# A change to a kernel

A Trainium2 kernel in raw Bass. Each change is traced through the code before it is run; then its result is given, and at the end why.

## The inputs

From the reference program:

~~~python
D_MODEL = 1024
BATCH = 1
SEQ = 512
DEPTH = 1
Q_BLOCK = 128
EPS = 1e-6
MLA_HEADS = 8
MLA_Q_LORA = 384
MLA_KV_LORA = 256
MLA_NOPE = 128
MLA_ROPE = 64
MLA_V = 128
ROPE_BASE = 10000.0
DSA_HEADS = 8
DSA_HEAD_DIM = 128
IDX_HEADS = 8
IDX_DIM = 64
DSA_TOPK_MAX = 256
NSA_HEADS = 8
NSA_GROUPS = 2
NSA_HEAD_DIM = 128
CMP_STRIDE = 16
CMP_LEN = 2 * CMP_STRIDE
CMP_HIDDEN = 256
SEL_BLOCK = 64
SEL_COUNT = 16
WINDOW = 512
REL_BUCKETS = 32
REL_MAX_DIST = 128
REL_HEADS = DSA_HEADS + NSA_HEADS
MEM_LEN = 256
CROSS_HEADS = 4
CROSS_HEAD_DIM = D_MODEL // CROSS_HEADS
D_FF = 4 * D_MODEL
N_BRANCH = 3
BRANCH_WIDTH = D_MODEL
NORM_PRE_MIX, NORM_POST_MIX, NORM_PRE_CROSS, NORM_MEM, NORM_POST_CROSS, NORM_PRE_MLP, NORM_POST_MLP = 0, 1, 2, 3, 4, 5, 6
N_NORMS = 7
D_IN = sum(IN_WIDTHS)
kernel_name = 'hybrid_mla_dsa_nsa_gated_block'
_drawn_inputs = setup_inputs
def setup_inputs(seed: int = 0) -> dict:
    key = jax.random.key(seed)
    ks = jax.random.split(key, 20)
    f32 = jnp.float32
    def nrm(k, shape):
        return jax.random.normal(k, shape, f32)
    def w(k, shape, fan_in):
        return nrm(k, shape) * fan_in ** -0.5
    dk = NSA_HEAD_DIM
    return {
        'x': nrm(ks[0], (BATCH, SEQ, D_MODEL)),
        'mem': nrm(ks[1], (BATCH, MEM_LEN, D_MODEL)),
        'positions': jnp.tile(jnp.arange(SEQ, dtype=jnp.int32)[None, :], (BATCH, 1)),
        'rel_bias': 0.5 * nrm(ks[2], (REL_BUCKETS, REL_HEADS)),
        'norm_gains': 1.0 + 0.05 * nrm(ks[3], (DEPTH, N_NORMS, D_MODEL)),
        'w_in': w(ks[4], (DEPTH, D_MODEL, D_IN), D_MODEL),
        'mla_q_norm': 1.0 + 0.05 * nrm(ks[5], (DEPTH, MLA_Q_LORA)),
        'mla_kv_norm': 1.0 + 0.05 * nrm(ks[6], (DEPTH, MLA_KV_LORA)),
        'mla_w_uq': w(ks[7], (DEPTH, MLA_Q_LORA, MLA_HEADS * (MLA_NOPE + MLA_ROPE)), MLA_Q_LORA),
        'mla_w_ukv': w(ks[8], (DEPTH, MLA_KV_LORA, MLA_HEADS * (MLA_NOPE + MLA_V)), MLA_KV_LORA),
        'nsa_cmp_pos': 0.5 * nrm(ks[9], (DEPTH, 2, CMP_LEN, dk)),
        'nsa_cmp_w1': w(ks[10], (DEPTH, 2, CMP_LEN * dk, CMP_HIDDEN), CMP_LEN * dk),
        'nsa_cmp_w2': w(ks[11], (DEPTH, 2, CMP_HIDDEN, dk), CMP_HIDDEN),
        'w_branch': w(ks[12], (DEPTH, N_BRANCH, BRANCH_WIDTH, D_MODEL), BRANCH_WIDTH),
        'w_out': w(ks[13], (DEPTH, D_MODEL, D_MODEL), D_MODEL),
        'cross_wq': w(ks[14], (DEPTH, D_MODEL, D_MODEL), D_MODEL),
        'cross_wkv': w(ks[15], (DEPTH, D_MODEL, 2 * D_MODEL), D_MODEL),
        'cross_wo': w(ks[16], (DEPTH, D_MODEL, D_MODEL), D_MODEL),
        'mlp_w1': w(ks[17], (DEPTH, D_MODEL, D_FF), D_MODEL),
        'mlp_w2': w(ks[18], (DEPTH, D_FF, D_MODEL), D_FF),
    }
def setup_inputs(seed=0):
    import zlib
    import numpy as np
    out = dict(_drawn_inputs(seed))
    spreads = {}
    factors = {'mla_q_norm': 3.792, 'mla_kv_norm': 2.708}
    for name, (base, spread) in spreads.items():
        noise = np.random.default_rng([zlib.crc32(name.encode()), seed]).standard_normal(out[name].shape)
        drawn = base * np.exp(spread * noise) if base else spread * noise
        out[name] = __import__('jax').numpy.asarray(drawn.astype(out[name].dtype))
    for name, factor in factors.items():
        out[name] = (out[name] * factor).astype(out[name].dtype)
    return out
~~~

## The kernel

This version passes the check below. Parts that the changes do not touch are left out, as marked.

~~~python
from contextlib import ExitStack
import numpy as np
import concourse.bass as bass
import concourse.mybir as mybir
F32 = mybir.dt.float32
F32R = mybir.dt.float32r
I32 = mybir.dt.int32
ALU = mybir.AluOpType
ACT = mybir.ActivationFunctionType
AX = mybir.AxisListType.X
P = 128
T = 512
NT = T // P
D = 1024
KD = D // P
# ... lines 16 to 26 left out
SW = 256
# ... lines 28 to 34 left out
def shape_constants():
# ... lines 36 to 39 left out
    onehot = (bucket[None, :] == np.arange(32)[:, None]).astype(np.float32)
# ... lines 41 to 54 left out
def layer(nc, a, out):
# ... lines 56 to 60 left out
    def sem(name):
        return ctx.enter_context(nc.semaphore(name))
    with ctx:
        raw = [at(f"raw{i}", [P, KD, SW], 8 * i) for i in range(2)]
        wh = [at(f"weight_high{i}", [P, KD, SW], 16 + 8 * i, F32R) for i in range(2)]
        wl = [at(f"weight_low{i}", [P, KD, SW], 32 + 8 * i, F32R) for i in range(2)]
        hTH = at("hidden_high", [P, KD, T], 48, F32R)
        hTL = at("hidden_low", [P, KD, T], 64, F32R)
# ... lines 69 to 76 left out
        xN = at("x_rows", [P, NT, D], 96)
# ... lines 78 to 133 left out
        ident = at("ident", [P, P], 206)
        small = at("small", [P, 288], 206.5)
        gains = small[:, 0:61]
        posT = small[:, 61:125]
# ... lines 138 to 152 left out
        gainRows = at("gain_rows", [64, P], 128)
        posRows = at("pos_rows", [64, P], 128.5)
        tab = at("bias_table", [32, 16], 129)
        onehot = at("onehot", [32, T], 130)
        biasRow = at("bias_row", [16, T + P], 166)
        rowSquares = [small[:, 61 + 8 * j:69 + 8 * j] for j in range(3)]
        rowRoot = [small[:, 85 + 4 * j:89 + 4 * j] for j in range(3)]
        rowRstd = [small[:, 97 + 4 * j:101 + 4 * j] for j in range(3)]
        preRoot = [small[:, 109 + 8 * j:113 + 8 * j] for j in range(2)]
        preRstd = [small[:, 113 + 8 * j:117 + 8 * j] for j in range(2)]
# ... lines 163 to 169 stand in the diff
        TURNED = [PT, S[0]]
        ATT = [S[1], OT]
        def flat(tile):
            return tile[:, :, :].rearrange("p k c -> p (k c)")
        def strip_of(p, h, cols):
# ... lines 175 to 178 left out
        win = a["w_in"][0].rearrange("(k p) c -> p k c", p=P)
        def square_slab(w, c0, c1, k0=0):
            return [(w[:, k0:k0 + KD, c0:c1], lambda t: t[:, :, 0:c1 - c0])]
        def rows(name, *i):
            w = a[name][0]
            for j in i:
                w = w[j]
            return w.rearrange("(k p) c -> p k c", p=P)
        slabs, slab_at = [], {}
# ... lines 188 to 194 stand in the diff
                          (win[:, :, C_NG:C_NG + 24], lambda t: t[:, :, P + 8:P + 32])])
        slab(("krik",), [(win[:, :, C_LAT + DQ + DKV:C_LAT + DQ + DKV + ROPE], lambda t: t[:, :, 0:ROPE]),
                         (win[:, :, C_IK:C_IK + 64], lambda t: t[:, :, ROPE:P])])
        slab(("iq", 0), square_slab(win, C_IQ, C_IQ + 256))
        slab(("iq", 1), square_slab(win, C_IQ + 256, C_IQ + 512))
        for p in range(4):
            slab(("uq", p), [(rows("mla_w_uq")[:, :, p * 384:(p + 1) * 384], lambda t: wide(t, 3, 384))])
            slab(("ukv", p), [(rows("mla_w_ukv")[:, :, p * 512:(p + 1) * 512], lambda t: wide(t, 2, 512))])
        def merge_slabs(b, after=lambda name, n: None):
            for n in range(GROUPS):
                slab(("bg", b, n), square_slab(win, C_BG + b * D + n * SW, C_BG + b * D + (n + 1) * SW))
                after("bg", n)
                slab(("bp", b, n), square_slab(rows("w_branch", b), n * SW, (n + 1) * SW))
# ... lines 208 to 260 left out
        SLABS = len(slabs)
        landed, counts = [], [0, 0]
# ... lines 263 to 269 left out
        split_at = [s + 1 + sum(h <= s for h in halved) for s in range(SLABS)]
        def half_pieces(s, dst, src):
            return [(dst[:, k:k + KD // 2, :], src[:, k:k + KD // 2, :]) for k in (0, KD // 2)]
        def split_pieces(s, dst, src):
            if s == slab_at["lat", 2]:
                return [(dst[:, :, 0:P + 32], src[:, :, 0:P + 32])]
            if s == slab_at["krik",]:
                return [(dst[:, :, 0:P], src[:, :, 0:P])]
            if slab_at["uq", 0] <= s < slab_at["uq", 0] + 8 and (s - slab_at["uq", 0]) % 2 == 0:
                d = wide(dst, 3, 384)[:, :, 0:256].rearrange("p k (h c) -> p k h c", h=2)
                e = wide(dst, 3, 384)[:, :, 256:384].rearrange("p k (x h c) -> p k x h c", x=2, h=2)
                r = wide(src, 3, 384).rearrange("p k (h c) -> p k h c", c=192)
                return [(d, r[:, :, :, 0:128]), (e[:, :, 0], r[:, :, :, 128:160]), (e[:, :, 1], r[:, :, :, 160:192])]
            if slab_at["ukv", 0] <= s < slab_at["ukv", 0] + 8 and (s - slab_at["ukv", 0]) % 2 == 0:
                return [(wide(dst, 2, 512), wide(src, 2, 512))]
            return [(dst[:, :, :], src[:, :, :])]
        product_at, takers, ready_at, used_at = {}, [], {}, {}
        events = [0]
        def part(s):
            events[0] += 1
            used_at[s] = events[0]
        def product(name, taker, s=None):
            product_at[name] = len(takers)
# ... lines 293 to 302 stand in the diff
        product(("iq", 1), "V", slab_at["iq", 1])
        for i in range(3):
            product(("latT", i), "V")
        for p in range(4):
            product(("m1", p), "A", slab_at["uq", p])
            product(("m2", p), "V", slab_at["uq", p])
            product(("m3", p), "A", slab_at["ukv", p])
            product(("m4", p), "A", slab_at["ukv", p])
        def compress_part(i):
            part(slab_at["cw", *i])
            ready_at["hid", i[0]] = events[0]
        def compress_products(name, n):
            if n:
                compress_part(compress_step(name, n))
            elif name == "bp":
                product("kc", "A", slab_at["kc",])
                product("vc", "A", slab_at["vc",])
        def merge_products(b, after=lambda name, n: None):
# ... lines 321 to 371 left out
        taken_count = [takers[:i + 1].count(t) for i, t in enumerate(takers)]
# ... lines 373 to 385 left out
        loaded = [sem("slab_loaded0"), sem("slab_loaded1")]
        high_ready = sem("slab_high_ready")
        low_ready = sem("slab_low_ready")
        product_ready = sem("product_ready")
        taken = {"A": sem("product_taken_by_act"), "V": sem("product_taken_by_dve")}
        act_step = sem("act_step")
        dve_step = sem("dve_step")
        x_scaled = sem("x_rows_scaled")
        xsum_ready = sem("x_square_sums")
# ... lines 395 to 400 stand in the diff
        sine_ready = sem("sine_ready")
        latsum_ready = sem("latent_square_sums")
        lat_scaled = sem("latent_scaled")
        lat_high = sem("latent_high_ready")
        index_ready = sem("index_scores_ready")
# ... lines 406 to 470 left out
        scratch = nc.dram_tensor("bias_scratch", (16, T + P), F32, kind="Internal").ap()
        block = ctx.enter_context(nc.Block())
        def out_row(w):
            return w[0].rearrange("(t p) d -> p t d", p=P)
        @block.sync
# ... lines 476 to 494 stand in the diff
            for s in range(2, slab_at["cw", 0, 0]):
                load(s)
            sp.wait_ge(attended_taken, 16)
            sp.dma_start(cmpW2[:, :, :, :].rearrange("p n k d -> p (n k) d"),
                         a["nsa_cmp_w2"][0].rearrange("n (k p) d -> p (n k) d", p=P)).then_inc(cmp2_loaded, 16)
            sp.dma_start(late[:, :, :], a["c_late"]).then_inc(cmp2_loaded, 16)
            for s in range(slab_at["cw", 0, 0], SLABS):
                load(s)
            for t in range(NT):
                for n in (1, 0):
                    sp.wait_ge(out_ready, 2 * t + 2 - n)
                    sp.dma_start(out_row(out)[:, t, n * T:(n + 1) * T], XN[:, t, n * T:(n + 1) * T]).then_inc(out_written, 16)
            sp.wait_ge(out_written, 16 * 2 * NT)
        @block.tensor
        def _(pe):
            def free(g):
                if g >= 2:
                    pe.wait_ge(taken[takers[g - 2]], taken_count[g - 2])
            def slab_half(s, half):
                pe.wait_ge(low_ready, split_at[s] - (s in halved and half == 0))
# ... lines 515 to 519 left out
            def t_mode(s, dst, cols, chunks, act, wait_chunk=None, k0=0, k_all=None, w0=0):
# ... lines 521 to 532 left out
            def n_mode(s, dst, cols, chunks, act, tiles=NT, k0=0, wait_tile=None):
                high, low = wh[s % 2], wl[s % 2]
                slab_half(s, 0)
                for t in range(tiles):
                    if wait_tile:
                        wait_tile(t)
                    for k in range(chunks):
                        if s in halved and t == 0 and k == KD // 2:
                            slab_half(s, 1)
                        mm = blocks3(dst(t), (act[0][:, k0 + k, t * P:(t + 1) * P], act[1][:, k0 + k, t * P:(t + 1) * P]),
                                     (cols(high, k), cols(low, k)), k == 0, k == chunks - 1)
                return mm
            def two(g):
                return [G[g % 2][:, 0, :], G[g % 2][:, 1, :]]
            def pair_cols(c0=0, c1=P):
                return [lambda t, k: t[:, k, c0:c0 + P], lambda t, k: t[:, k, c1:c1 + P]]
            def tokens_out(g):
                v = G[g % 2][:, :, :].rearrange("p b (t c) -> p (b t) c", c=SW)
                return lambda t: v[:, t, :]
            hT = (hTH, hTL)
# ... lines 553 to 577 stand in the diff
            n_mode(s, lambda t: v(t)[:, 0:P + 32], lambda t, k: t[:, k, 0:P + 32], KD, hT).then_inc(product_ready, 1)
            g = product_at["krik"]
            free(g)
            t_mode(slab_at["krik",], two(g)[0:1], both[0:1], KD, hT).then_inc(product_ready, 1)
            for i in range(2):
                g = product_at["iq", i]
                free(g)
                t_mode(slab_at["iq", i], two(g), both, KD, hT).then_inc(product_ready, 1)
            pe.wait_ge(lat_scaled, NT)
            for i in range(3):
                g = product_at["latT", i]
                free(g)
                for b in range(2 if i < 2 else 1):
                    for t in range(NT):
                        c = (2 * i + b) * P
                        mm = pe.transpose(G[g % 2][:, b, t * P:(t + 1) * P], latN[:, t, c:c + P], ident[:, :])
# ... lines 594 to 599 stand in the diff
                    if n >= 2:
                        pe.wait_ge(index_taken, n - 1)
                    pe.matmul(S[n % 2][:, 0:(i + 1) * P], iqT[:, h // 2, i * P:(i + 1) * P],
                              ikT[h % 2][:, 0:(i + 1) * P], start=True, stop=True).then_inc(index_ready, 1)
                    n += 1
            pe.wait_ge(index_taken, INDEX_TILES)
            def score_tile(n, terms, cols):
                if n >= 3:
                    pe.wait_ge(score_taken, n - 2)
                for j, (q, k) in enumerate(terms):
# ... lines 610 to 650 left out
            lat = (latH, latL)
# ... lines 652 to 656 left out
            def mla_v(p):
# ... lines 658 to 661 left out
                n_mode(s, lambda t: v[:, t, :, :],
                       lambda t, k: wide(t, 2, 512)[:, k, :].rearrange("p (h c) -> p h c", c=256)[:, :, P:2 * P],
                       2, (latH[:, 3:5, :], latL[:, 3:5, :])).then_inc(product_ready, 1)
            for p in range(4):
# ... lines 666 to 668 left out
                if p == 0:
                    pe.wait_ge(taken["V"], taken_count[product_at["latT", 2]])
                t_mode(s, two(g), [uq_cols(0), uq_cols(128)], 3, lat).then_inc(product_ready, 1)
                g = product_at["m2", p]
                free(g)
                t_mode(s, two(g)[0:1], [uq_cols(256)], 3, lat).then_inc(product_ready, 1)
# ... lines 675 to 679 left out
                t_mode(s, two(g), [lambda t, k: wide(t, 2, 512)[:, k, 0:P], lambda t, k: wide(t, 2, 512)[:, k, 256:384]],
                       2, (latH[:, 3:5, :], latL[:, 3:5, :]), ahead(begin, 2) if p else None).then_inc(product_ready, 1)
# ... lines 682 to 685 left out
                pe.wait_ge(taken["V"], taken_count[product_at["m2", p]])
                pe.wait_ge(taken["A"], taken_count[product_at["m3", p]])
# ... lines 688 to 696 left out
            pe.wait_ge(taken["A"], taken_count[product_at["m4", 3]])
            def merge(b, last_values, after=lambda name, n: None):
                begin, finish = last_values
                for n in range(GROUPS):
                    g = product_at["bg", b, n]
                    free(g)
                    t_mode(slab_at["bg", b, n], two(g), both, KD, hT, None if n else ahead(begin, KD)).then_inc(product_ready, 1)
# ... lines 704 to 708 left out
                    t_mode(slab_at["bp", b, n], two(g), both, KD, (oTH, oTL),
                           lambda k: pe.wait_ge(attended_taken, 8 * b + k + 1)).then_inc(product_ready, 1)
# ... lines 711 to 715 left out
            def dsa_v(p):
                g = product_at["dv", p]
                free(g)
                n_mode(slab_at["dv", p], tokens_out(g), all_cols, KD, hT).then_inc(product_ready, 1)
            for p in range(4):
                if p:
                    begin, finish = dsa_values(p - 1)
                for name in ("dq", "dk"):
                    g = product_at[name, p]
                    free(g)
                    t_mode(slab_at[name, p], two(g), both, KD, hT,
                           ahead(begin, KD) if p and name == "dk" else None).then_inc(product_ready, 1)
# ... lines 728 to 731 left out
                pe.wait_ge(taken["A"], taken_count[product_at["dq", p]])
                pe.wait_ge(taken["V"], taken_count[product_at["dk", p]])
# ... lines 734 to 740 left out
            pe.wait_ge(taken["A"], taken_count[product_at["dv", 3]])
            def hidden_rows(kv, c):
# ... lines 743 to 752 left out
                mm.then_inc(product_ready, 1)
            def compress_rows(name, n):
                if n:
                    hidden_rows(*compress_step(name, n))
                elif name == "bp":
                    for part_of in ("kc", "vc"):
                        g = product_at[part_of]
                        free(g)
                        t_mode(slab_at[part_of,], two(g), both, KD, hT).then_inc(product_ready, 1)
            merge(1, dsa_values(3), compress_rows)
            def turn_hidden():
# ... lines 764 to 771 left out
                mm.then_inc(product_ready, 1)
            def compress():
# ... lines 774 to 776 left out
                pe.wait_ge(taken["V"], taken_count[product_at["hidT"]])
# ... lines 778 to 783 left out
                mm.then_inc(product_ready, 1)
# ... lines 785 to 793 left out
            def features(name, i, at_chunk=None):
                g = product_at[name, i]
                free(g)
                t_mode(slab_at[name, i], two(g), both, KD, hT, at_chunk).then_inc(product_ready, 1)
            def nsa_v(r):
                g = product_at["vv", r]
                free(g)
                n_mode(slab_at["vv", r], tokens_out(g), all_cols, KD, hT,
                       wait_tile=None if r else lambda t: turn_hidden() if t == NT - 1 else None).then_inc(product_ready, 1)
# ... lines 803 to 810 left out
            for p in range(4):
# ... lines 812 to 820 left out
                pe.wait_ge(taken["A"], taken_count[product_at["nq", p]])
                pe.wait_ge(taken["V"], taken_count[product_at["kk", r] if r else product_at["cmp"]])
# ... lines 823 to 837 left out
                if p % 2 == 0:
                    pe.wait_ge(taken["A"], taken_count[product_at["vv", r]])
# ... lines 840 to 851 left out
            def free_tile(name, n, t):
                g = product_at[(*name, n - 1, t)] if n else product_at[(*name, 0, 0)] - 2 + t // 2
                pe.wait_ge(taken[takers[g]], taken_count[g])
# ... lines 855 to 872 left out
            def row_projection(j, name, act, chunk_ready, after_slab, after_tile):
                for kk in range(2):
                    for k in range(4):
                        chunk_ready(4 * kk + k)
                    for t in range(NT):
# ... lines 878 to 880 left out
                        if kk or t == NT - 1:
                            mm.then_inc(product_ready, 1)
# ... lines 883 to 886 left out
                for t, kk in steps:
# ... lines 888 to 890 left out
                    if kk or t == NT - 1:
                        mm.then_inc(product_ready, 1)
                    after_tile(t, kk)
            def free_rows(name, half):
                g = product_at[(*name, 1, 2 * half + 1)]
                pe.wait_ge(taken["V"], taken_count[g])
# ... lines 897 to 899 left out
            for n in range(GROUPS):
# ... lines 901 to 905 left out
                t_mode(slab_at["ck", n], [G[g % 2][:, b, 0:MEM] for b in range(2)], both, KD, mem).then_inc(product_ready, 1)
                turn_hidden_rows(0, n)
            for n in range(2):
                g = product_at["cv", n]
                free(g)
                for kk in range(2):
# ... lines 912 to 921 left out
                    mm.then_inc(product_ready, 1)
# ... lines 923 to 939 left out
            for n in range(GROUPS):
# ... lines 941 to 944 left out
                t_mode(slab_at["cq", n], two(g), both, KD, hT).then_inc(product_ready, 1)
                if n:
                    cross_values(n - 1)
                pe.wait_ge(taken["A"], taken_count[g])
# ... lines 949 to 964 left out
            def up_half(n, half):
# ... lines 966 to 968 left out
                dst = [G[g % 2][:, b, c] for b in range(2)]
# ... lines 970 to 978 left out
            for n in range(2):
                up_half(n, 1).then_inc(product_ready, 1)
            up = (h1H, h1L)
            for f in range(2):
                for n in range(0 if f else 2, 8):
                    g = product_at["up", f, n]
                    if n < 2:
                        pe.wait_ge(taken["A"], taken_count[product_at["down", 0, 1, 2 * n + 1]])
                    else:
                        free(g)
                    t_mode(slab_at["up", f, n], two(g), both, KD, hT).then_inc(product_ready, 1)
                for n in range(2):
                    name = ("down", f)
                    together = f == 1 and n == 1
                    for kk in range(2 if together else 4):
                        pe.wait_ge(up_ready, 8 * f + 2 * kk + 2)
                        for t in range(NT):
# ... lines 996 to 998 left out
                            if kk == 3 or t == NT - 1:
                                mm.then_inc(product_ready, 1)
                    if together:
                        for t in range(NT):
                            for kk in range(2, 4):
                                mm = rows_tile(slab_at["down", f, n, kk], name, t, up, 4 * kk, False, kk == 3)
                                if kk == 3 or t == NT - 1:
                                    mm.then_inc(product_ready, 1)
        @block.scalar
        def _(act):
            roots = [0]
            def ready(name):
                act.wait_ge(product_ready, ready_at[name])
            def copy(dst, src, scale=1.0):
                return nc.scalar.activation(dst, src, ACT.Copy, scale=scale)
            def high(s):
                if s >= SLABS:
                    return
                act.wait_ge(loaded[s % 2], landed[s])
                if s >= 2:
                    act.wait_ge(product_ready, used_at[s - 2])
                if s in halved:
                    for dst, src in half_pieces(s, wh[s % 2], raw[s % 2]):
                        copy(dst, src).then_inc(high_ready, 1)
                    return
                for dst, src in split_pieces(s, wh[s % 2], raw[s % 2]):
                    ins = copy(dst, src)
                ins.then_inc(high_ready, 1)
            def bank(name):
                return G[product_at[name] % 2]
            def root(tile):
                nc.scalar.activation(tile, tile, ACT.Sqrt).then_inc(root_done, 1)
                roots[0] += 1
            junk = vN[:, :, :].rearrange("p t c -> p (t c)")
            def x_root(t):
                act.wait_ge(xroot_ready, t + 1)
# ... lines 1035 to 1041 stand in the diff
            nc.scalar.activation(spare, eps, ACT.Sqrt)
            for t in range(NT):
                act.wait_ge(s_x[t], 16)
                if t:
                    act.wait_ge(xsum_ready, t)
                nc.scalar.activation(junk, xN[:, t, :], ACT.Square, accum_out=stat[:, t:t + 1]).then_inc(xsum_ready, 1)
# ... lines 1048 to 1056 stand in the diff
                ready(("lat", i))
                copy(latN[:, :, i * SW:(i + 1) * SW], bank(("lat", i))[:, :, :].rearrange("p b (t c) -> p (b t) c", c=SW)).then_inc(taken["A"], 1)
                high(i + 2)
            act.wait_ge(angle_ready, 1)
            nc.scalar.activation(sinT[:, :], sinT[:, :], ACT.Sin)
            nc.scalar.activation(cosT[:, :], cosT[:, :], ACT.Sin).then_inc(sine_ready, 1)
            ready(("lat", 2))
            v = bank(("lat", 2))[:, :, :].rearrange("p b (t c) -> p (b t) c", c=SW)
            copy(iw, v[:, :, P:P + 8])
            copy(gateN[:, :, :], v[:, :, P + 8:P + 32])
            copy(latN[:, :, 512:640], v[:, :, 0:P]).then_inc(taken["A"], 1)
            high(slab_at["lat", 2] + 2)
# ... lines 1069 to 1079 left out
            copy(iqT[:, 0:2, :], bank(("iq", 0))[:, :, :]).then_inc(taken["A"], 1)
# ... lines 1081 to 1089 left out
            for i in range(1, NT):
                for h in range(8):
# ... lines 1092 to 1094 left out
                    nc.scalar.activation(relu[:, n % 2, 0:(i + 1) * P], S[n % 2][:, 0:(i + 1) * P], ACT.Relu).then_inc(index_taken, 1)
# ... lines 1096 to 1109 left out
            def turned(heads, m):
                begun = m + 2
                def head_out(att):
                    act.wait_ge(attended_ready, att + 1)
                    copy(oTH[:, att % 8, :], ATT[att % 2][:, :]).then_inc(attended_high, 1)
                waiting = None
                for att, tiles in heads:
                    for n, (rows, cols) in enumerate(tiles):
                        if m >= begun:
                            act.wait_ge(turned_ready, m + 1)
                            copy(probsT[0:rows, m % 3, 0:cols], TURNED[m % 2][0:rows, 0:cols]).then_inc(probsT_ready, 1)
# ... lines 1121 to 1126 left out
            for p in range(4):
                s = slab_at["uq", p]
                ready(("m1", p))
                copy(qT[:, :, :], bank(("m1", p))[:, :, :]).then_inc(taken["A"], 1)
# ... lines 1131 to 1136 left out
                copy(kT[:, :, :], bank(("m3", p))[:, :, :]).then_inc(taken["A"], 1)
# ... lines 1138 to 1143 left out
                copy(vN[:, :, :], bank(("m4", p))[:, :, :].rearrange("p b (t c) -> p (b t) c", c=SW)).then_inc(taken["A"], 1)
# ... lines 1145 to 1148 left out
            def merge(b, tiles, first_tile):
                heads = [(8 * b + 6 + h, tiles) for h in range(2)]
                turned_begin(heads, first_tile)
                for n in range(GROUPS):
# ... lines 1153 to 1155 left out
                    if n or b:
                        last = product_at["bp", b, n - 1] if n else product_at["bp", b - 1, GROUPS - 1]
                        act.wait_ge(taken["V"], taken_count[last])
                    nc.scalar.activation(sig[:, :, :], bank(("bg", b, n))[:, :, :], ACT.Sigmoid).then_inc(taken["A"], 1)
# ... lines 1160 to 1174 left out
            def compress_inputs():
                for kv, (name, dst) in enumerate((("kc", kcT), ("vc", vcT))):
                    ready(name)
                    copy(dst[:, :, :], bank(name)[:, :, :]).then_inc(taken["A"], 1)
# ... lines 1179 to 1184 left out
            def compress_hidden(kv):
                ready(("hid", kv))
                nc.scalar.activation(hidR[:, kv, :], S[kv][0:2 * NC, 0:SW], ACT.Gelu_apprx_tanh).then_inc(hid_taken, 1)
            def merged_split(n):
                act.wait_ge(merge_added, GROUPS + n + 1)
                copy(mgH[:, 2 * n:2 * n + 2, :], merged[:, 2 * n:2 * n + 2, :]).then_inc(merged_high, 1)
            merge(0, causal, 24)
            for p in range(4):
                ready(("dq", p))
                if p == 0:
                    act.wait_ge(taken["V"], taken_count[product_at["bp", 0, GROUPS - 1]])
                copy(qT[:, :, :], bank(("dq", p))[:, :, :], HEAD_SCALE).then_inc(taken["A"], 1)
# ... lines 1197 to 1206 left out
                copy(vN[:, :, :], bank(("dv", p))[:, :, :].rearrange("p b (t c) -> p (b t) c", c=SW)).then_inc(taken["A"], 1)
# ... lines 1208 to 1213 left out
            def nsa_query(p):
                ready(("nq", p))
                copy(qT[:, :, :], bank(("nq", p))[:, :, :], HEAD_SCALE).then_inc(taken["A"], 1)
            def nsa_value(r):
                ready(("vv", r))
                copy(vN[:, :, :], bank(("vv", r))[:, :, :].rearrange("p b (t c) -> p (b t) c", c=SW)).then_inc(taken["A"], 1)
            for name, i in NSA_BEGIN:
                if name == "nq":
                    act.wait_ge(taken["V"], taken_count[product_at["bp", 1, GROUPS - 1]])
# ... lines 1223 to 1272 left out
            def hidden_tile_high(j, t):
                act.wait_ge(hturned[j], t + 1)
                copy(hTH[:, :, t * P:(t + 1) * P], W[:, :, :].rearrange("p b (k c) -> p (b k) c", c=P)).then_inc(hhigh[j], 1)
# ... lines 1276 to 1306 left out
            for n in range(2):
                high(slab_at["cv", n, 0] + 2)
                ready(("cv", n))
                copy(vxN[:, :, n * T:(n + 1) * T], bank(("cv", n))[:, :, :]).then_inc(taken["A"], 1)
                high(slab_at["cv", n, 1] + 2)
            def cross_turned(n):
                for j in range(2):
                    m = 2 * n + j
                    act.wait_ge(cturned_ready, m + 1)
                    copy(probXT[:, j, :], (PT, S[0])[j][:, :]).then_inc(cprobsT_ready, 1)
                for b in range(2):
                    act.wait_ge(catt_ready, 2 * n + b + 1)
                    copy(coH[:, 2 * n + b, :], (OT, S[1])[b][:, :]).then_inc(catt_high, 1)
            for n in range(GROUPS):
                ready(("cq", n))
                copy(qT[:, :, :], bank(("cq", n))[:, :, :], CROSS_SCALE).then_inc(taken["A"], 1)
# ... lines 1323 to 1349 left out
            def up_split(n):
                act.wait_ge(up_squared, n + 1)
                copy(h1H[:, 2 * (n % 8):2 * (n % 8) + 2, :], h1[:, n % 2, :, :]).then_inc(up_high, 1)
            for f in range(2):
                for n in range(8):
# ... lines 1355 to 1358 left out
                    nc.scalar.activation(h1[:, n % 2, :, :], bank(("up", f, n))[:, :, :], ACT.Relu).then_inc(taken["A"], 1)
# ... lines 1360 to 1365 left out
                for n in range(2):
                    for kk in range(3):
                        high(slab_at["down", f, n, kk] + 2)
                    for t in range(NT):
                        if f == 0:
                            ready(("down", f, n, t))
                            copy(yN[:, t, n * T:(n + 1) * T], G[(product_at["down", 0, 0, 0] + t // 2) % 2][:, t % 2, :]).then_inc(taken["A"], 1)
                        else:
                            act.wait_ge(taken["V"], taken_count[product_at["down", 1, n, t]])
# ... lines 1375 to 1379 left out
        def _(dve):
# ... lines 1381 to 1386 left out
            def ready(name):
                dve.wait_ge(product_ready, ready_at[name])
            def bank(name):
                return G[product_at[name] % 2]
            def low(s):
                if s >= SLABS:
                    return
                if s in halved:
                    halves = zip(half_pieces(s, wl[s % 2], raw[s % 2]), half_pieces(s, wh[s % 2], raw[s % 2]))
                    for n, ((dst, src), (hi, _)) in enumerate(halves):
                        dve.wait_ge(high_ready, split_at[s] - 1 + n)
                        V.tensor_tensor(dst, src, hi.bitcast(F32), ALU.subtract).then_inc(low_ready, 1)
                    return
                dve.wait_ge(high_ready, split_at[s])
                pieces = zip(split_pieces(s, wl[s % 2], raw[s % 2]), split_pieces(s, wh[s % 2], raw[s % 2]))
                for (dst, src), (hi, _) in pieces:
                    ins = V.tensor_tensor(dst, src, hi.bitcast(F32), ALU.subtract)
                ins.then_inc(low_ready, 1)
            def rest(dst, src, hi, gain):
                return V.scalar_tensor_tensor(dst, src, gain, hi.bitcast(F32), ALU.mult, ALU.subtract)
            def root_arg(dst, src, width):
                return V.tensor_scalar(dst, src, 1.0 / width, EPS, ALU.mult, ALU.add)
            V.memset(biasRow[:, 0:P], NEG)
            V.memset(eps, EPS).then_inc(eps_ready, 1)
            def x_scale(t):
                dve.wait_ge(root_done, t + 1)
                link(V.reciprocal(rstat[:, t:t + 1], nstat[:, t:t + 1]))
                if t == 0:
                    dve.wait_ge(s_gain, 16)
                V.scalar_tensor_tensor(xN[:, t, :], xN[:, t, :], rstat[:, t:t + 1], gainRow[:, :], ALU.mult, ALU.mult).then_inc(x_scaled, 1)
# ... lines 1417 to 1440 stand in the diff
            MAGIC = 1.5 * 2.0 ** 23
            C1 = 6.28125
            C2 = 2 * np.pi - C1
            PI = 3.1415925
            for dst, quarter in ((sinT, 0.0), (cosT, 0.25)):
# ... lines 1446 to 1448 left out
                link(V.scalar_tensor_tensor(dst[:, :], turns[:, :], -C1, angle[:, :], ALU.mult, ALU.add))
                link(V.scalar_tensor_tensor(dst[:, :], turns[:, :], -C2, dst[:, :], ALU.mult, ALU.add))
                ins = V.tensor_scalar(dst[:, :], dst[:, :], PI, -PI, ALU.min, ALU.max)
            ins.then_inc(angle_ready, 1)
            def rotate(name, dst):
                ready(name)
                b = bank(name)
                V.tensor_tensor(dst[:, :], b[:, 0, :], cosT[:, :], ALU.mult)
                V.tensor_tensor(ropeTmp[0:64, :], b[64:128, 0, :], sinT[64:128, :], ALU.mult)
                link(V.tensor_tensor(ropeTmp[64:128, :], b[0:64, 0, :], sinT[0:64, :], ALU.mult))
                V.tensor_tensor(dst[:, :], dst[:, :], ropeTmp[:, :], ALU.add).then_inc(taken["V"], 1)
# ... lines 1460 to 1473 left out
                V.tensor_copy(ikT[1][64:128, :], b[64:128, 0, :]).then_inc(taken["V"], 1)
# ... lines 1475 to 1491 left out
            V.tensor_copy(iqT[:, 2:4, :], bank(("iq", 1))[:, :, :]).then_inc(taken["V"], 1)
# ... lines 1493 to 1500 left out
            dve.wait_ge(taken["A"], taken_count[product_at["lat", 2]])
# ... lines 1502 to 1550 left out
            def head_low(att):
                dve.wait_ge(attended_high, att + 1)
                V.tensor_tensor(oTL[:, att % 8, :], ATT[att % 2][:, :], oTH[:, att % 8, :].bitcast(F32), ALU.subtract).then_inc(attended_taken, 1)
# ... lines 1554 to 1566 left out
            def merge(b):
                for n in range(GROUPS):
# ... lines 1569 to 1580 left out
                    dve.wait_ge(taken["A"], taken_count[product_at["bg", b, n]])
# ... lines 1582 to 1597 left out
            def merged_low(n):
                dve.wait_ge(merged_high, n + 1)
                c = slice(2 * n, 2 * n + 2)
                V.tensor_tensor(mgL[:, c, :], merged[:, c, :], mgH[:, c, :].bitcast(F32), ALU.subtract).then_inc(merged_ready, 1)
            def compress_inputs():
                for t in flatH + flatL:
                    V.memset(t[:, FLAT:].bitcast(F32), 0.0)
                for kv, src in enumerate((kcT, vcT)):
                    name = ("kc", "vc")[kv]
                    dve.wait_ge(taken["A"], taken_count[product_at[name]])
# ... lines 1608 to 1622 left out
            for p in range(4):
                low(slab_at["dq", p] + 2)
                ready(("dk", p))
                V.tensor_copy(kT[:, :, :], bank(("dk", p))[:, :, :]).then_inc(taken["V"], 1)
# ... lines 1627 to 1644 left out
            def nsa_key(r):
                ready(("kk", r))
                dve.wait_ge(merge_added, GROUPS)
                V.tensor_copy(kT[:, :, :], bank(("kk", r))[:, :, :]).then_inc(taken["V"], 1)
# ... lines 1649 to 1655 left out
            for p in range(4):
# ... lines 1657 to 1660 left out
                if p == 0:
                    ready("hidT")
                    V.tensor_copy(hid[:, :, :, :].rearrange("p v k c -> p (v k c)"), bank("hidT")[:, 0, 0:8 * NC]).then_inc(taken["V"], 1)
                    ready("cmp")
                    V.tensor_copy(kcmpT[:, :], bank("cmp")[:, 0, 0:2 * NC])
                    V.tensor_copy(vcmp[0:NC, :, :], bank("cmp")[0:NC, 1, 0:2 * P].rearrange("p (r c) -> p r c", c=P)).then_inc(taken["V"], 1)
# ... lines 1667 to 1678 left out
                for h in range(2):
# ... lines 1680 to 1687 left out
                    V.tensor_tensor(t, t, m.unsqueeze(2).broadcast_to((P, NT, NC)), ALU.subtract).then_inc(cmpmax_ready, 1)
# ... lines 1689 to 1713 left out
            def cross_key(n):
                ready(("ck", n))
                V.tensor_copy(kxT[:, 2 * n:2 * n + 2, :], bank(("ck", n))[:, :, 0:MEM]).then_inc(taken["V"], 1)
# ... lines 1717 to 1736 left out
            def hidden_tile_low(j, t):
                c = slice(t * P, (t + 1) * P)
                dve.wait_ge(hhigh[j], t + 1)
                V.tensor_tensor(hTL[:, :, c], W[:, :, :].rearrange("p b (k c) -> p (b k) c", c=P),
                                hTH[:, :, c].bitcast(F32), ALU.subtract).then_inc(hlow[j], 1)
# ... lines 1742 to 1772 left out
            def cross_low(n):
                for b in range(2):
                    c = 2 * n + b
                    dve.wait_ge(catt_high, c + 1)
                    V.tensor_tensor(coL[:, c, :], (OT, S[1])[b][:, :], coH[:, c, :].bitcast(F32), ALU.subtract).then_inc(catt_taken, 1)
            for n in range(GROUPS):
                if n:
                    cross_low(n - 1)
                for i in range(NT):
                    m = n * NT + i
                    dve.wait_ge(cross_ready, m + 1)
                    V.tensor_reduce(negmax[:, i:i + 1], S[m % 2][:, 0:MEM], AX, ALU.max, negate=True).then_inc(cmax_ready, 1)
# ... lines 1785 to 1808 left out
            def up_low(n):
                dve.wait_ge(up_high, n + 1)
                c = slice(2 * (n % 8), 2 * (n % 8) + 2)
                V.tensor_tensor(h1L[:, c, :], h1[:, n % 2, :, :], h1H[:, c, :].bitcast(F32), ALU.subtract).then_inc(up_ready, 1)
            for f in range(2):
# ... lines 1814 to 1818 left out
                for n in range(2):
                    for kk in range(3):
                        low(slab_at["down", f, n, kk] + 2)
                    if f:
                        for t in range(NT):
                            ready(("down", 1, n, t))
                            y = yN[:, t, n * T:(n + 1) * T]
                            dve.wait_ge(taken["A"], taken_count[product_at["down", 0, n, t]])
                            V.tensor_tensor(y, G[(product_at["down", 1, 0, 0] + t // 2) % 2][:, t % 2, :], y, ALU.add).then_inc(taken["V"], 1)
                            if n:
                                dve.wait_ge(taken["V"], taken_count[product_at["down", 1, n, t]])
# ... lines 1830 to 1844 left out
                            y = yN[:, t, 0:T]
                            V.tensor_tensor(y, y, gainPost[2][:, 0:T], ALU.mult).then_inc(first_scaled, 1)
        @block.gpsimd
        def _(pool):
            Q = nc.gpsimd
# ... lines 1850 to 1862 stand in the diff
                pool.dma_start(strips[:, k % 2, :, :], src).then_inc(strips_loaded[k % 2], 16)
            pool.wait_ge(scratch_written, 16)
            pool.wait_ge(product_ready, ready_at["m4", 3])
            load_strips(0)
            load_strips(1)
# ... lines 1868 to 1880 left out
            def merge(b):
                for n in range(GROUPS):
                    if b == 2 and n == GROUPS - 1:
                        pool.wait_ge(product_ready, ready_at["bg", 2, n])
                        pool.dma_start(memN[:, :, :], out_row(a["mem"])).then_inc(mem_loaded, 16)
                    pool.wait_ge(taken["V"], taken_count[product_at["bp", b, n]])
                    m = merged[:, 2 * n:2 * n + 2, :]
                    Q.tensor_tensor(m, m, gated[:, :, :], ALU.add).then_inc(merge_added, 1)
            merge(1)
            pool.wait_ge(product_ready, ready_at["hid", 1])
# ... lines 1891 to 1898 left out
            def load_gain(dst, norm, signal):
                pool.dma_start(dst[:, :], a["norm_gains"][0, norm].partition_broadcast(P)).then_inc(signal, 16)
# ... lines 1901 to 1912 left out
            for n in range(16):
                pool.wait_ge(taken["A"], taken_count[product_at["up", n // 8, n % 8]])
                t = h1[:, n % 2, :, :]
                Q.tensor_tensor(t, t, t, ALU.mult).then_inc(up_squared, 1)
# ... lines 1917 to 1931 left out
~~~

## The check

Each version is built for the chip and then run in the instruction-level simulator with its race detector on. The run must end, and the outputs must be finite and agree with the reference within bounds. A version can fail by a data race, a semaphore race, a deadlock, NaN or inf, wrong values, a read of memory that it has not written, or a refusal by the build. The simulator fills memory that was never written with NaN and refuses most reads of bytes that still belong to an earlier tile. The race detector takes semaphore waits and drains, with what follows from them, as order. Queue order serves between TensorE's matmuls and transposes, except in the row-tile case below; on another engine it does not order a compute instruction's write after an earlier compute instruction's read, whatever the distance. It also counts as data races, when nothing orders them, two engines on one PSUM bank and 32-partition quadrant, reads included; two matmuls from different row tiles of one tiling mode into one bank and quadrant; and two Pool instructions in which different Q7 cores both read or both write the same 16 partitions, the cores being counted from each operand's start partition. A wait on an engine's compute instruction covers its earlier compute instructions. Most reads of SBUF or PSUM bytes last written under another tensor's name are refused, padding included.

## Change 1, to the kernel above

~~~diff
--- before.py
+++ after.py
@@ -163,7 +163,8 @@
         def ps(name, shape):
             return ctx.enter_context(nc.psum_tensor(name, shape, F32))
         G = [ps("dense0", [P, 2, T]), ps("dense1", [P, 2, T])]
-        S = [ps("score0", [P, T]), ps("score1", [P, T])]
+        SS = ps("score", [P, 2, T])
+        S = [SS[:, 0, :], SS[:, 1, :]]
         W = ps("turned", [P, 2, T])
         PT, OT = W[:, 0, :], W[:, 1, :]
         SCORE = [S[0], S[1], PT]
@@ -188,7 +189,7 @@
         def slab(name, pieces):
             slab_at[name] = len(slabs)
             slabs.append(pieces)
-        slab(("lat", 0), square_slab(win, 0, 256))
+        slab(("lat", 0), [(win[:, k:k + KD // 2, 0:256], lambda t, k=k: t[:, k:k + KD // 2, :]) for k in (0, KD // 2)])
         slab(("lat", 1), square_slab(win, 256, 512))
         slab(("lat", 2), [(win[:, :, 512:512 + P], lambda t: t[:, :, 0:P]),
                           (win[:, :, C_IK + 64:C_IK + 72], lambda t: t[:, :, P:P + 8]),
@@ -293,10 +294,16 @@
             takers.append(taker)
             part(s)
             ready_at[name] = events[0]
-        product("setup", "V")
-        for i in range(4):
-            product(("x", i), "V")
-        for i in range(3):
+        XB = [W, SS, G[1], W]
+        for i in range(NT - 1):
+            part(None)
+            ready_at["x", i] = events[0]
+        part(None)
+        ready_at["x", NT - 1] = events[0]
+        product(("lat", 0), "A", slab_at["lat", 0])
+        part(None)
+        ready_at["setup"] = events[0]
+        for i in range(1, 3):
             product(("lat", i), "A", slab_at["lat", i])
         product("krik", "V", slab_at["krik",])
         product(("iq", 0), "A", slab_at["iq", 0])
@@ -395,6 +402,8 @@
         xroot_ready = sem("x_root_arg")
         root_done = sem("root_done")
         hidden_high = sem("hidden_high_ready")
+        hidden_split = sem("hidden_split")
+        setup_taken = sem("setup_taken")
         bias_row_ready = sem("bias_row_ready")
         scratch_written = sem("scratch_written")
         angle_ready = sem("angle_ready")
@@ -476,19 +485,19 @@
         def _(sp):
             for t in range(NT):
                 sp.dma_start(xN[:, t, :], out_row(a["x"])[:, t, :]).then_inc(s_x[t], 16)
+            def load(s):
+                if s >= 2:
+                    sp.wait_ge(low_ready, split_at[s - 2])
+                for src, view in slabs[s]:
+                    sp.dma_start(view(raw[s % 2]), src).then_inc(loaded[s % 2], 16)
+            load(0)
             sp.dma_start(gainRows[0:56, :], a["norm_gains"][0].rearrange("n (k p) -> (n k) p", p=P)).then_inc(s_setup, 16)
             sp.dma_start(gainRows[56:59, :], a["mla_q_norm"][0].rearrange("(k p) -> k p", p=P)).then_inc(s_setup, 16)
             sp.dma_start(gainRows[59:61, :], a["mla_kv_norm"][0].rearrange("(k p) -> k p", p=P)).then_inc(s_setup, 16)
             sp.dma_start(posRows[:, :], a["nsa_cmp_pos"][0].rearrange("n l d -> (n l) d")).then_inc(s_setup, 16)
             sp.dma_start(tab[:, :], a["rel_bias"]).then_inc(s_setup, 16)
             sp.dma_start(onehot[:, :], a["c_onehot"]).then_inc(s_setup, 16)
-            def load(s):
-                if s >= 2:
-                    sp.wait_ge(low_ready, split_at[s - 2])
-                for src, view in slabs[s]:
-                    sp.dma_start(view(raw[s % 2]), src).then_inc(loaded[s % 2], 16)
-            for s in range(2):
-                load(s)
+            load(1)
             sp.dma_start(turn, a["c_turn"]).then_inc(s_pos, 16)
             sp.dma_start(posI[:, :], a["positions"][0].partition_broadcast(P)).then_inc(s_pos, 16)
             sp.dma_start(strip0[:, :], a["c_strip"]).then_inc(s_strip0, 16)
@@ -553,25 +562,28 @@
             both = pair_cols()
             def all_cols(t, k):
                 return t[:, k, :]
-            g = product_at["setup"]
             pe.wait_ge(s_ident, 16)
+            def turn_x(t):
+                pe.wait_ge(x_scaled, t + 1)
+                if t == NT - 1:
+                    pe.wait_ge(hidden_split, 1)
+                for k in range(KD):
+                    mm = pe.transpose(XB[t][:, k // 4, k % 4 * P:(k % 4 + 1) * P], xN[:, t, k * P:(k + 1) * P], ident[:, :])
+                mm.then_inc(product_ready, 1)
+            for t in range(NT - 1):
+                turn_x(t)
+            def hidden_tile(t):
+                if t == 1:
+                    turn_x(NT - 1)
+                pe.wait_ge(hidden_split, t + 1)
+            g, s = product_at["lat", 0], slab_at["lat", 0]
+            n_mode(s, tokens_out(g), all_cols, KD, hT, wait_tile=hidden_tile).then_inc(product_ready, 1)
             pe.wait_ge(s_setup, 6 * 16)
-            pe.transpose(G[0][:, 0, 0:61], gainRows[0:61, :], ident[0:61, 0:61])
-            pe.transpose(G[0][:, 0, 64:128], posRows[:, :], ident[0:64, 0:64])
-            pe.matmul(G[0][0:16, 1, :], tab[:, :], onehot[:, :], start=True, stop=True).then_inc(product_ready, 1)
-            for t in range(NT):
-                g = product_at["x", t]
-                free(g)
-                pe.wait_ge(x_scaled, t + 1)
-                for k in range(KD):
-                    mm = pe.transpose(G[g % 2][:, k // 4, k % 4 * P:(k % 4 + 1) * P], xN[:, t, k * P:(k + 1) * P], ident[:, :])
-                mm.then_inc(product_ready, 1)
-            def hidden_tile(t):
-                pe.wait_ge(taken["V"], taken_count[product_at["x", t]])
-            for i in range(2):
-                g, s = product_at["lat", i], slab_at["lat", i]
-                free(g)
-                n_mode(s, tokens_out(g), all_cols, KD, hT, wait_tile=None if i else hidden_tile).then_inc(product_ready, 1)
+            pe.transpose(SS[:, 0, 0:61], gainRows[0:61, :], ident[0:61, 0:61])
+            pe.transpose(SS[:, 0, 64:128], posRows[:, :], ident[0:64, 0:64])
+            pe.matmul(SS[0:16, 1, :], tab[:, :], onehot[:, :], start=True, stop=True).then_inc(product_ready, 1)
+            g, s = product_at["lat", 1], slab_at["lat", 1]
+            n_mode(s, tokens_out(g), all_cols, KD, hT).then_inc(product_ready, 1)
             g, s = product_at["lat", 2], slab_at["lat", 2]
             free(g)
             v = tokens_out(g)
@@ -594,6 +606,7 @@
                 mm.then_inc(product_ready, 1)
             pe.wait_ge(taken["A"], taken_count[product_at["iq", 0]])
             pe.wait_ge(taken["V"], taken_count[product_at["iq", 1]])
+            pe.wait_ge(setup_taken, 1)
             n = 0
             for i in range(1, NT):
                 for h in range(8):
@@ -1035,7 +1048,7 @@
                 root(nstat[:, t:t + 1])
             def x_high(t):
                 ready(("x", t))
-                copy(hTH[:, :, t * P:(t + 1) * P], bank(("x", t))[:, :, :].rearrange("p b (k c) -> p (b k) c", c=P)).then_inc(hidden_high, 1)
+                copy(hTH[:, :, t * P:(t + 1) * P], XB[t][:, :, :].rearrange("p b (k c) -> p (b k) c", c=P)).then_inc(hidden_high, 1)
             nc.scalar.dma_start(ident[:, :], a["c_ident"]).then_inc(s_ident, 16)
             nc.scalar.dma_start(gainRow[:, :], a["norm_gains"][0, 0].partition_broadcast(P)).then_inc(s_gain, 16)
             act.wait_ge(eps_ready, 1)
@@ -1048,9 +1061,11 @@
                 if t:
                     x_root(t - 1)
             x_root(NT - 1)
-            x_high(0)
-            high(0)
-            for t in range(1, NT):
+            for k, (dst, src) in enumerate(half_pieces(0, wh[0], raw[0])):
+                x_high(k)
+                act.wait_ge(loaded[0], 16 * (k + 1))
+                copy(dst, src).then_inc(high_ready, 1)
+            for t in range(2, NT):
                 x_high(t)
             high(1)
             for i in range(2):
@@ -1417,24 +1432,28 @@
             def x_low(t):
                 c = slice(t * P, (t + 1) * P)
                 dve.wait_ge(hidden_high, t + 1)
-                V.tensor_tensor(hTL[:, :, c], bank(("x", t))[:, :, :].rearrange("p b (k c) -> p (b k) c", c=P),
-                                hTH[:, :, c].bitcast(F32), ALU.subtract).then_inc(taken["V"], 1)
+                V.tensor_tensor(hTL[:, :, c], XB[t][:, :, :].rearrange("p b (k c) -> p (b k) c", c=P),
+                                hTH[:, :, c].bitcast(F32), ALU.subtract).then_inc(hidden_split, 1)
             for t in range(NT):
                 dve.wait_ge(xsum_ready, t + 1)
                 root_arg(nstat[:, t:t + 1], stat[:, t:t + 1], D).then_inc(xroot_ready, 1)
                 if t:
                     x_scale(t - 1)
-            ready("setup")
-            b0 = bank("setup")
-            V.tensor_copy(gains, b0[:, 0, 0:61])
-            V.tensor_copy(posT, b0[:, 0, 64:128])
-            V.tensor_copy(biasRow[:, P:], b0[0:16, 1, :]).then_inc(taken["V"], 1)
+            x_low(0)
             x_scale(NT - 1)
-            for t in range(NT):
+            x_low(1)
+            dve.wait_ge(low_ready, 1)
+            dve.wait_ge(high_ready, 2)
+            c = slice(KD // 2, KD)
+            V.tensor_tensor(wl[0][:, c, :], raw[0][:, c, :], wh[0][:, c, :].bitcast(F32), ALU.subtract).then_inc(low_ready, 1)
+            for t in range(2, NT):
                 x_low(t)
-            dve.wait_ge(low_ready, 2)
             low(1)
             low(slab_at["lat", 0] + 2)
+            ready("setup")
+            V.tensor_copy(gains, SS[:, 0, 0:61])
+            V.tensor_copy(posT, SS[:, 0, 64:128])
+            V.tensor_copy(biasRow[:, P:], SS[0:16, 1, :]).then_inc(setup_taken, 1)
             dve.wait_ge(s_pos, 32)
             link(V.tensor_copy(angle[:, :], posI[:, :]))
             link(V.tensor_scalar(angle[:, :], angle[:, :], turn[:, 0:1], None, ALU.mult))
@@ -1850,13 +1869,12 @@
             for t in ikT:
                 Q.memset(t[:, :], 0.0).then_inc(index_zeroed, 1)
             Q.memset(krT[0][:, :], 0.0).then_inc(rope_zeroed, 1)
-            for k in range(2):
-                pool.wait_ge(high_ready, k + 1)
-                c = slice(k * KD // 2, (k + 1) * KD // 2)
-                Q.tensor_tensor(wl[0][:, c, :], raw[0][:, c, :], wh[0][:, c, :].bitcast(F32), ALU.subtract).then_inc(low_ready, 1)
+            pool.wait_ge(high_ready, 1)
+            c = slice(0, KD // 2)
+            Q.tensor_tensor(wl[0][:, c, :], raw[0][:, c, :], wh[0][:, c, :].bitcast(F32), ALU.subtract).then_inc(low_ready, 1)
             pool.wait_ge(x_scaled, NT)
             Q.memset(krT[1][:, :], 0.0).then_inc(rope_zeroed, 1)
-            pool.wait_ge(taken["V"], taken_count[product_at["setup"]])
+            pool.wait_ge(setup_taken, 1)
             pool.dma_start(scratch, biasRow[:, :]).then_inc(scratch_written, 16)
             def load_strips(k):
                 src = bass.AP(scratch.tensor, 2 * k * (T + P) + 1, [(1, P), (T + P, 2), (1, T)])
~~~

### Trace

1. Hunks in order.
 - PSUM: `score0` and `score1` become one tensor `SS` [P, 2, T]; `S` becomes two slices of it.
 - Slab ("lat", 0): one piece becomes two, chunks 0-3 and 4-7, both signalling `loaded[0]`.
 - Product list: setup and the four x products leave `takers`; `XB = [W, SS, G[1], W]`; `ready_at` gets explicit events.
 - Semaphores `hidden_split` and `setup_taken` are added.
 - Sync queue: `load(0)` moves ahead of the setup DMAs, `load(1)` behind them.
 - PE: three x turns, lat 0 with the fourth turn inside it, setup into `SS`, then lat 1 without `free`; index scores wait `setup_taken`.
 - ACT: `x_high` reads `XB[t]`; slab 0's high halves interleave with `x_high(0)` and `x_high(1)`, waiting `loaded[0]` at 16 and 32.
 - DVE: `x_low` signals `hidden_split`; DVE takes slab 0's second low half; the setup copies move later.
 - Pool: only the first low half of slab 0 remains; the scratch DMA waits `setup_taken`.

2. PSUM space and operand forms. `G` takes 4 banks, `SS` 2 and `W` 2, which gives 8 of 8 as before. `S[n % 2][:, 0:(i + 1) * P]` and `S[kv][0:2 * NC, 0:SW]` slice a two-dimensional AP. `PT` is such an AP too, from `W[:, 0, :]`, and is sliced the same way. Each matmul still stays within one 512-column bank.

3. Event numbers. The list gives x0=1, x1=2, x2=3, x3=4, lat0=5, setup=6, lat1=7, lat2=8. PE's increments: three turns give 1, 2, 3. Inside lat 0, `hidden_tile(1)` runs `turn_x(3)`, giving 4. The end of lat 0 gives 5, the setup matmul 6, lat 1 gives 7. They agree. `used_at[0]` is 5, the value on which `high(2)` waits.

4. Do the bank reuses hold? Product indices are now lat0=0, lat1=1, lat2=2.
 - Lat 0 writes `G[0]`, which is fresh.
 - `turn_x(2)` writes `G[1]`, and lat 1 writes it later. PE passed `hidden_split` >= 4 at tile 3 of lat 0, so x2's readers are done. `x_low(t)` itself waits `hidden_high` >= t+1, which covers ACT's read.
 - `turn_x(3)` rewrites `W` after `hidden_split` >= 1, so x0 has been read by both engines.
 - Setup rewrites `SS` after `hidden_split` >= 4, covering x1.
 - The index scores write `SS` after `pe.wait_ge(setup_taken, 1)`.
 - Lat 2 with g=2 waits for `taken["A"]` >= 1, which is lat 0's copy.
 All of these close. The transposes between tiles 0 and 1 of lat 0 go to `W`, so they do not clear bits in `G[0]`; tile 0's group is also complete by then.

5. Is there a cycle in the startup? DVE runs root args 0-3 and scales 0-2, then `x_low(0)`, which waits for ACT's `x_high(0)`. ACT reaches that after `x_root(3)`, which needs `xroot_ready` 4, already issued. ACT then copies half 0 (`high_ready` 1), Pool gives `low_ready` 1, and `x_high(1)` needs only product_ready 2. `x_scale(3)` and `x_low(1)` follow, then DVE waits for `low_ready` 1 and `high_ready` 2 and raises `low_ready` to 2. PE's tile 0 needs 1 and then 2; tile 1 issues `turn_x(3)`; `x_high(3)` proceeds to `high(1)`. `low(2)` stands before `ready("setup")`, but needs only lat 0's product (5) and `load(2)`, which is gated by `low_ready` 2. Neither depends on setup. No cycle appears.

6. Do the two producers of `low_ready` order themselves? Pool raises it to 1. DVE issues its increment after `dve.wait_ge(low_ready, 1)`, so value 1 can only be Pool's and value 2 DVE's. This closes.

7. Does each wait on `loaded[0]` name a definite DMA? The slab's two pieces go out back to back in `load(0)`: `for src, view in slabs[s]: sp.dma_start(view(raw[s % 2]), src).then_inc(loaded[s % 2], 16)`. Nothing separates them, since s=0 skips the wait. Both are in flight on one semaphore. ACT's first trip (k=0) executes `act.wait_ge(loaded[0], 16)` and then copies `raw[0]` chunks 0-3 into `wh[0]`.
 The Trainium skill's DMA page says that a DMA's 16 is a sum of increments from engines that finish independently. It also says that two DMAs in flight sharing a semaphore can fill each other's count, and that completion on an issuing queue is not FIFO.
 For example, 9 increments from piece 0 and 7 from piece 1 make 16 while seven engines' shares of piece 0 are missing. The wait can be met by different increments.

8. Could something else order piece 0 before the copy? ACT's preceding waits are `product_ready` for x0, the `s_x[t]` waits, `xsum_ready` and `xroot_ready`. The x DMAs have their own semaphores and were issued earlier; they say nothing about a later DMA. PE does not touch slab 0 before `low_ready`. Pool's low half waits `high_ready` 1, which is downstream of the same weak wait. Nothing else stands between them. The following wait, `loaded[0]` >= 32, is the full total of both pieces and is sound, but it comes after the copy of half 0.
 The older path waited `landed[s]`, a slab's whole total, in `high`. The x rows use one semaphore per tile, `s_x[t]`, so neither has this shape.

9. Do later waits on `loaded[0]` stay countable? `load(2)` waits `low_ready` 2, after both halves were read, so slab 2's increments start from 32. `landed` is computed in left-out lines; whether it follows the piece count cannot be read there.

10. Later setup reads: `gainRows`, `posRows`, `tab` and `onehot` at 128 to 132 KiB are now read after lat 0's product. Whether `latN` overlaps them is in left-out lines, so no finding rests on it. `gains`, `posT` and `biasRow` are written by DVE after `ready("setup")`; the scratch DMA waits `setup_taken`.

11. Weighing. Banks, events and startup progress close. The fault is ACT's wait for 16 on `loaded[0]` with two unordered DMAs both adding to it. It exists on every schedule as an ambiguity of the wait. The stale read of `raw[0]` chunks 0-3 is its consequence, and shows as a data race only if the detector reaches the memory access first. The wait comes before the copy, so the semaphore race is the likelier first report. The remaining doubt is whether the simulator treats two DMAs of one queue as finishing in order.

Verdict before the run: it fails with a semaphore race (chance of passing: 13 in 100).

### Result

The version failed with a semaphore race.

~~~text
SemaphoreRace: Activation (I-8348) waits for semaphore $112 slab_loaded0 >= 16, which can be met by SP (I-142) (incremented it to 16) and also by SP (I-143) (incremented it to 32): on hardware the wait may pass after either.
~~~

## Trying a fix

Step 7 found it: I-8348 is ACT's k=0 wait for 16 on `slab_loaded0`; I-142 and I-143 are slab 0's two pieces. Half 0 needs its own semaphore. Issuing both halves outside the slab list leaves one 16 on `loaded[0]`, the passing version's count.

~~~diff
--- before.py
+++ after.py
@@ -190,5 +190,5 @@
             slab_at[name] = len(slabs)
             slabs.append(pieces)
-        slab(("lat", 0), [(win[:, k:k + KD // 2, 0:256], lambda t, k=k: t[:, k:k + KD // 2, :]) for k in (0, KD // 2)])
+        slab(("lat", 0), square_slab(win, 0, 256))
         slab(("lat", 1), square_slab(win, 256, 512))
         slab(("lat", 2), [(win[:, :, 512:512 + P], lambda t: t[:, :, 0:P]),
@@ -404,4 +404,5 @@
         hidden_high = sem("hidden_high_ready")
         hidden_split = sem("hidden_split")
+        first_half_loaded = sem("first_half_loaded")
         setup_taken = sem("setup_taken")
         bias_row_ready = sem("bias_row_ready")
@@ -491,5 +492,6 @@
                 for src, view in slabs[s]:
                     sp.dma_start(view(raw[s % 2]), src).then_inc(loaded[s % 2], 16)
-            load(0)
+            for k, signal in ((0, first_half_loaded), (KD // 2, loaded[0])):
+                sp.dma_start(raw[0][:, k:k + KD // 2, :], win[:, k:k + KD // 2, 0:256]).then_inc(signal, 16)
             sp.dma_start(gainRows[0:56, :], a["norm_gains"][0].rearrange("n (k p) -> (n k) p", p=P)).then_inc(s_setup, 16)
             sp.dma_start(gainRows[56:59, :], a["mla_q_norm"][0].rearrange("(k p) -> k p", p=P)).then_inc(s_setup, 16)
@@ -1064,5 +1066,5 @@
             for k, (dst, src) in enumerate(half_pieces(0, wh[0], raw[0])):
                 x_high(k)
-                act.wait_ge(loaded[0], 16 * (k + 1))
+                act.wait_ge((first_half_loaded, loaded[0])[k], 16)
                 copy(dst, src).then_inc(high_ready, 1)
             for t in range(2, NT):
~~~

Each half's wait for 16 now has a single DMA that can meet it. Slab 2's load adds to `loaded[0]` only after `low_ready` 2, downstream of both waits, and `landed` likely counts one piece again. One more semaphore is used. A hidden second fault is possible where `krT[1]` or another left-out tile shares bytes with the setup rows, which are now read later. The printed banks, events and waits close. Chance of passing: 80 in 100.

The patched version passed the check.

The patched version passed, so the check accepts one semaphore per half; it was not run on a chip. The patch cures the fault and keeps both halves' DMAs in flight and ACT's start on the first. It gives up the two-piece slab entry and spends one semaphore more. The forecast's reading of `landed` and its worry over `krT[1]` were guesses at left-out lines. No hunk was tested alone.

## Why change 1 failed

The rule comes from the message and from the Trainium skill's DMA page: completion is not in issue order on a queue. Where DMAs add to one semaphore, an increment that a wait did not count is safe only when ordered after the wait or after the counted increments; piece 1's was neither. Before the change slab 0 was one DMA, and `high` waited for `landed[s]`. A chip could be harmed: ACT and Pool could read parts of `raw[0]` before they land.

The trace in hindsight. The verdict before the run was right. Step 7 decided it, and step 8 closed the other ways of ordering the two pieces. The result settles step 11's "remaining doubt is whether the simulator treats two DMAs of one queue as finishing in order": it does not. The patched version's pass supports the closures of banks, events and startup in steps 2 to 6. Step 8's list of ACT's preceding waits leaves out the one on `eps_ready`; it follows from a DVE memset and orders neither piece of slab 0, so the conclusion stands. Step 9 left `landed` open and step 10 the place of `latN`, both on left-out lines; neither carried the verdict.

To carry over. When several DMAs add to one semaphore, as when one load is split so that a consumer can start on the first part, check whether a wait for less than the full total can be met by a later DMA. It can, unless the later DMA's increments are ordered after the wait or after the increments that the wait counts.
